# A change to a kernel

A Trainium2 kernel in raw Bass. Each change is traced through the code before it is run; then its result is given, and at the end why.

## The inputs

From the reference program:

~~~python
D_MODEL = 2048
BATCH = 1
SEQ = 256
DEPTH = 1
N_META = 16
CHUNK = 64
NORM_EPS = 1e-6
NEG_BIG = -1e30
F_FLOOR = 1e-12
BRANCH_WIDTH = 1024
N_BRANCH = 3
A_HEADS = 8
A_DK = 128
A_DV = BRANCH_WIDTH // A_HEADS
B_HEADS = 4
B_DQK = 128
B_DV = BRANCH_WIDTH // B_HEADS
B_CONV = 4
C_HEADS = 16
C_DH = BRANCH_WIDTH // C_HEADS
C_DECAY_RANK = 64
C_ICLR_RANK = 64
C_LN_EPS = 64e-5
SPLITS = (
    A_HEADS * A_DK, A_HEADS * A_DK, BRANCH_WIDTH, BRANCH_WIDTH,
    B_HEADS * B_DQK, B_HEADS * B_DQK, BRANCH_WIDTH, BRANCH_WIDTH,
    B_HEADS, B_HEADS, BRANCH_WIDTH,
    BRANCH_WIDTH, BRANCH_WIDTH, BRANCH_WIDTH, C_DECAY_RANK, C_ICLR_RANK,
    BRANCH_WIDTH,
    D_MODEL, D_MODEL, D_MODEL,
)
N_IN = sum(SPLITS)
C_SHIFT_WIDTH = 3 * BRANCH_WIDTH + C_DECAY_RANK + C_ICLR_RANK
_first_inputs = first_inputs
_narrow_inputs = first_inputs
DEPTH_2 = 2
D_MIX = 2 * D_MODEL
EPS = 1e-6
POOL_WIDTH = D_MIX // 4
POOL_WINDOWS = (2, 4, 8, 16)
POOL_GROUP = POOL_WIDTH // 4
def setup_inputs(seed=0):
    out = dict(first_inputs(seed))
    for name, value in second_inputs(seed + 1).items():
        if name != "x":
            out[name + "_2"] = value
    return out
def setup_inputs(seed=0):
    import zlib
    import numpy as np
    out = dict(_drawn_inputs(seed))
    spreads = {}
    factors = {'meta_tokens_2': 8.0,
     'pre_norm_w_2': 6.095,
     'post_norm_w_2': 8.0,
     'pool_scale_2': 8.0,
     'conv_b_2': 64.0,
     'dt_bias_2': 4.188,
     'a_log_2': 15.417,
     'd_skip_2': 64.0,
     'ssd_norm_w_2': 64.0}
    for name, (base, spread) in spreads.items():
        noise = np.random.default_rng([zlib.crc32(name.encode()), seed]).standard_normal(out[name].shape)
        drawn = base * np.exp(spread * noise) if base else spread * noise
        out[name] = jnp.asarray(drawn.astype(out[name].dtype))
    for name, factor in factors.items():
        out[name] = (out[name] * factor).astype(out[name].dtype)
    return out
~~~

## The kernel

This version passes the check below. Parts that the changes do not touch are left out, as marked.

~~~python
from contextlib import ExitStack
import numpy as np
import concourse.bass as bass
from concourse import mybir
ALU = mybir.AluOpType
ACT = mybir.ActivationFunctionType
F32 = mybir.dt.float32
U8 = mybir.dt.uint8
AX_X = mybir.AxisListType.X
P = 128
D = 2048
KT = D // P
SEQ, META = 256, 16
T = SEQ + META
# ... lines 15 to 35 left out
def shape_constants():
    eye = np.eye(P, dtype=np.float32)
    ones = np.ones((P, P), np.float32)
    blk = np.kron(np.eye(2, dtype=np.float32), np.ones((64, 64), np.float32))
# ... lines 40 to 52 left out
    floats = np.concatenate([eye, ones, blk, reset, small, causal, pick, inverse], axis=1)
# ... lines 54 to 56 left out
for _n, _w in (("eye", P), ("ones", P), ("blk", P), ("reset", T), ("small", N_SMALL * C), ("causal", P),
# ... lines 58 to 70 left out
def vector_columns(stacks):
    at = {}
    for g, stack in enumerate(stacks):
        row = 0
        for name, n in stack:
            at[name] = g * P + row
            row += n
# ... lines 78 to 84 stand in the diff
    out = []
    swaps = []
    for d in (128, 64):
        rot = d // 4
# ... lines 89 to 91 left out
        cos, sin, swap = np.ones((d, T), np.float32), np.zeros((d, T), np.float32), np.zeros((d, d), np.float32)
# ... lines 93 to 99 left out
        swaps.append(np.kron(np.eye(n, dtype=np.float32), swap))
    return np.concatenate(out + swaps, axis=1).astype(np.float32)
STACKS2 = []
for _n, _stack in enumerate(PV2):
    _row = 0
    for _name, _rows in _stack:
        STACKS2.append((_name, _rows, _n * P, _row))
# ... lines 107 to 111 left out
    def go(self, k=1):
        self.n += k
        return self.n
# ... lines 115 to 120 left out
def build(nc, ins, out):
# ... lines 122 to 124 left out
    with ctx:
# ... lines 126 to 133 left out
        G = sb("G", [P, 7, W8, T])
        tok = sb("tok", [P, 3072])
# ... lines 136 to 143 left out
        eye, ones, blk64, reset = const("eye"), const("ones"), const("blk"), const("reset")
# ... lines 145 to 150 left out
        def across(v, n=W8, width=T):
            return v.unsqueeze(2).to_broadcast([P, n, width])
# ... lines 153 to 158 left out
        S = {name: sem(name) for name in NAMES}
# ... lines 160 to 162 left out
        work_full, work_free = S["work_full"], S["work_free"]
        turn_full, turn_free = S["turn_full"], S["turn_free"]
        count = {e: Counts() for e in ("sp", "pe", "act", "dve", "pool")}
        tiles = {e: count[e]["tiles"] for e in ("sp", "pe", "act", "dve")}
        work = {e: count[e]["work"] for e in ("pe", "dve")}
        work["act"] = Turn()
        turns = {e: count[e]["turns"] for e in ("pe", "act")}
        uses = {"pe": [count["pe"][f"slot{s}"] for s in range(SLOTS)]}
        x_tok = [flat(G[:, i])[:, 0:D] for i in range(2)]
        m_tok = flat(G[:, 2])[0:META, 0:D]
        ssq, rstd3 = sm[:, 352:356], sm[:, 356:359]
# ... lines 174 to 179 stand in the diff
        def tbank(n):
            return bank[6 + (n - 1) % 2]
        last_use = [None] * SLOTS
        def slot_load(sp, s, src, k=KT, width=BLK):
# ... lines 184 to 202 left out
        def section_pe(pe, n, rhs, first=0):
            at = [u.go(n) - n for u in uses["pe"]]
            t0 = tiles["pe"].go(8 * n) - 8 * n
            with pe.Fori(0, n) as i:
                for s in range(SLOTS):
                    pe.wait_ge(w_loaded[s], i * 16 + 16 * (at[s] + 1))
                    for j in range(2):
                        pe.wait_ge(proj_free, i * 8 + (t0 + 2 * s + j + 1))
                        for k in range(KT):
                            mm = pe.matmul(bank[j][:, first:T], ring[:, s, k, j * P:(j + 1) * P], rhs[:, k, first:T],
                                           start=(k == 0), stop=(k == KT - 1))
                        mm.then_inc(proj_full, 1)
        def chasing_section_pe(pe, first, ready):
            for s in range(SLOTS):
                pe.wait_ge(w_loaded[s], 16 * uses["pe"][s].go())
                for j in range(2):
                    pe.wait_ge(proj_free, tiles["pe"].go())
                    for k in range(KT):
                        if s == j == 0:
                            ready(k)
                        mm = pe.matmul(bank[j][:, first:T], ring[:, s, k, j * P:(j + 1) * P], xnT[:, k, first:T],
                                       start=(k == 0), stop=(k == KT - 1))
                    mm.then_inc(proj_full, 1)
        def section_act(act, n, dst, function=ACT.Copy, scale=1.0, first=0):
            t0 = tiles["act"].go(8 * n) - 8 * n
            with act.Fori(0, n) as i:
                for j in range(8):
                    act.wait_ge(proj_full, i * 8 + (t0 + j + 1))
                    act.activation(dst[:, bass.ds(i * 8 + j, 1), first:T], bank[j % 2][:, first:T].unsqueeze(1), function,
                                   scale=scale).then_inc(proj_free, 1)
        SQ = float(D) ** -0.5
        def rms_act(act, src, squares, first=0):
            act.activation(squares[:, :, first:T], src[:, :, first:T], ACT.Square, scale=SQ).then_inc(S["rms_sq"], 1)
            rms_root_act(act, first)
        norm_uses = []
        def norm_bank(act):
            u = norm_uses[count["act"]["norms"].go() - 1]
            act.wait_ge(work_full, u)
            return wbank(u)
        def rms_root_act(act, first=0):
            row = sm[:, first:T]
            act.preload_act_table(ACT.Ln)
            act.activation(row, norm_bank(act)[:, first:T], ACT.Ln, bias=eps[:, 0:1]).then_inc(work_free, 1)
            act.drain()
            act.activation(row, row, ACT.Exp, scale=-0.5).then_inc(S["rms_rstd"], 1)
        def rms_pe(pe, squares, first=0):
            pe.wait_ge(S["rms_sq"], count["pe"]["rms_sq"].go())
            u = work["pe"].go()
            norm_uses.append(u)
            pe.wait_ge(work_free, u)
            b = wbank(work["pe"].n)
# ... lines 254 to 268 stand in the diff
            for k in range(KT):
                yield v.scalar_tensor_tensor(dst[:, k, first:T], src[:, k, first:T], gain[:, k:k + 1], sm[:, first:T],
                                             ALU.mult, ALU.mult)
            v.drain()
        NM = D // BLK // 2
# ... lines 274 to 303 left out
        def merge_pe(pe, b, y):
            pe.wait_ge(S["y_ready"], b + 1)
# ... lines 306 to 332 left out
        def sums_pe(pe, src, n, weights, per=1):
            for h in range(n):
                u = work["pe"].go()
                pe.wait_ge(work_free, u)
                for j in range(per):
                    mm = pe.matmul(wbank(u)[:, 0:T], weights, src[:, per * h + j, :], start=(j == 0), stop=(j == per - 1))
                mm.then_inc(work_full, 1)
        def silu_times(v, y, tmp, z, exps, count):
            v.wait_ge(exps, count)
# ... lines 342 to 359 left out
        tok3 = tok[:, 0:3072].rearrange("p (i c) -> p i c", i=3)
# ... lines 361 to 365 left out
        def hgrn_act(act):
            q, f = g[0], g[1]
            section_act(act, 1, q, first=META)
# ... lines 369 to 377 left out
            section_act(act, 1, g[3], first=META)
# ... lines 379 to 401 left out
            for h in range(8):
                u = work["act"].go()
                act.wait_ge(work_full, u)
                act.activation(g[4][:, h, :], wbank(u)[:, 0:T], ACT.Copy).then_inc(work_free, 1)
# ... lines 406 to 414 left out
        def hgrn_pe(pe):
# ... lines 416 to 425 left out
            for n, m in enumerate([0] + ENDS + [None]):
                pe.wait_ge(S["hg_m"], n + 1)
                kk, qq = (g[1], g[0]) if m == 0 else (g[2], g[2])
                for h in range(8):
                    u = work["pe"].go()
                    pe.wait_ge(work_free, u)
                    b = wbank(u)
# ... lines 433 to 449 left out
            for h in range(8):
                u = work["pe"].go()
                pe.wait_ge(work_free, u)
                b, c = wbank(u), slice(h * P, (h + 1) * P)
# ... lines 454 to 463 left out
            sums_pe(pe, g[5], 8, ones)
            gate_products(pe, (KT - 5 - len(ENDS) - 1) * KT - 12)
        def hgrn_dve(v):
# ... lines 467 to 509 left out
            def scores(n, m):
                for h in range(8):
                    u = work["dve"].go()
                    v.wait_ge(work_full, u)
                    b = wbank(u)
# ... lines 515 to 518 left out
                    else:
# ... lines 520 to 522 left out
                        v.copy_predicated(att[:, h], mask.unsqueeze(1).to_broadcast([P, 2, P]),
# ... lines 524 to 526 left out
            for n, m in enumerate(ENDS + [None]):
# ... lines 528 to 537 left out
                if m:
                    (pe_, po), (se, so) = halves(g[4], m), halves(g[5], m)
                    shape = [P] + list(po.shape[1:])
                    v.tensor_tensor(se, se, po[:, :, :, m - 1:m].to_broadcast(shape), ALU.add)
                    v.drain()
                    v.tensor_tensor(po, po, pe_[:, :, :, m - 1:m].to_broadcast(shape), ALU.add)
# ... lines 544 to 547 left out
            for h in range(8):
                u = work["dve"].go()
                v.wait_ge(work_full, u)
                v.tensor_scalar(g[2][:, h, :], wbank(u)[:, 0:T], 1.0 / P, EPS, ALU.mult, ALU.add).then_inc(work_free, 1)
# ... lines 552 to 561 left out
            v.nop().then_inc(S["y_ready"], 1)
# ... lines 563 to 588 left out
        def one_hot(rows, c):
            return eye[0:rows, c:c + 1].to_broadcast([rows, P])
# ... lines 591 to 599 left out
        def mlstm_pe(pe):
# ... lines 601 to 608 left out
            for i, (t0, n) in enumerate(TT):
                mm = pe.transpose(wbank(u)[0:n, 4 * i:4 * i + 4], ROWS[:, IG, t0:t0 + n], eye[0:4, 0:4])
# ... lines 611 to 613 left out
            for h in range(B_HEADS):
                for row in (GMAX, B_):
                    u = work["pe"].go()
                    pe.wait_ge(work_free, u)
                    pe.matmul(wbank(u)[:, 0:T], one_hot(4, h), ROWS[:, row, :], start=True, stop=True)\
# ... lines 619 to 621 left out
                for (at, t0), (_, n) in zip(E_AT, TT):
                    mm = pe.matmul(wbank(u)[0:n, at:at + T - t0], g[5][:, 4 + h, t0:t0 + n], g[5][:, h, t0:T],
# ... lines 624 to 628 left out
                for out_tile in range(3):
                    u = work["pe"].go()
                    pe.wait_ge(work_free, u)
                    for q, (q0, qn) in enumerate(TT):
                        for i in range(q + 1):
                            n = TT[i][1]
                            v0 = h * 256 + out_tile * P
                            lhsT = ones[0:n, :] if out_tile == 2 else tok3[0:n, i, v0:v0 + P]
                            at = E_AT[i][0] + q0 - E_AT[i][1]
                            mm = pe.matmul(wbank(u)[:, q0:q0 + qn], lhsT, sc[0:n, at:at + qn],
# ... lines 639 to 643 left out
            sums_pe(pe, g[4], B_HEADS, ones, per=2)
# ... lines 645 to 683 left out
        def mlstm_dve(v):
# ... lines 685 to 705 left out
            v.wait_ge(S["bias_in"], 32)
# ... lines 707 to 732 left out
            v.tensor_copy(gcol[:, 0:2, :], wbank(u)[:, 0:8].rearrange("p (i h) -> p i h", i=2)).then_inc(work_free, 1)
            v.drain()
            for h in range(B_HEADS):
# ... lines 736 to 745 left out
                v.tensor_copy(mt, wbank(u)[:, 0:T]).then_inc(work_free, 1)
# ... lines 747 to 752 left out
                v.tensor_tensor(sc[:, 0:416], wbank(u)[:, 0:416], sc[:, 0:416], ALU.mult).then_inc(work_free, 1)
# ... lines 754 to 766 left out
                for j in range(2):
                    v.tensor_tensor(g[4][:, 2 * h + j, :], wbank(un + j)[:, 0:T], mld, ALU.mult).then_inc(work_free, 1)
# ... lines 769 to 778 left out
            for h in range(B_HEADS):
                u = work["dve"].go()
                v.wait_ge(work_full, u)
                v.tensor_scalar(g[0][:, h, :], wbank(u)[:, 0:T], 1.0 / 256, EPS, ALU.mult, ALU.add).then_inc(work_free, 1)
# ... lines 783 to 796 left out
            v.nop().then_inc(S["y_ready"], 1)
# ... lines 798 to 813 left out
        first = flat(hT[:, 4:KT])
# ... lines 815 to 862 left out
        def rwkv_pe(pe):
            def use():
                u = work["pe"].go()
                pe.wait_ge(work_free, u)
                return wbank(u)
# ... lines 868 to 872 left out
            def both(out, lhsT, rhs, start=True, stop=True):
# ... lines 874 to 877 left out
            def pairs(out, lhsT, rhs, start=True, stop=True):
                for j in range(W8):
                    mm = both(out[:, C * j:C * (j + 1)], lhsT[:, j, :], rhs[:, j, :], start and (stop or j == 0),
# ... lines 881 to 896 left out
            b = use()
# ... lines 898 to 911 left out
            for q in range(4):
                for j in (2 * q, 2 * q + 1):
                    for src in (g[5], g[1]):
                        b = use()
                        for c in range(NC):
                            mm = both(b[:, P * c:P * (c + 1)], src[:, j, span(c)], G[:, 0:7:6, j, span(c)])
                        mm.then_inc(work_full, 1)
                b = use()
                for i in range(2):
                    for c in range(NC):
                        n = C * (NC * i + c)
                        mm = both(b[:, n:n + C], g[6][:, 2 * q + i, span(c)], g[5][:, 2 * q + i, span(c)])
# ... lines 924 to 926 left out
                if q == 0:
                    ready()
                    b = use()
                    for i in range(2):
                        mm = both(b[:, C * i:C * (i + 1)], lakM[:, i, :], vM[:, i, :])
                    mm.then_inc(work_full, 1)
            def offsets(i):
                m, q = STEPS[i]
                b = use()
                for n, lt, M, MT in step_blocks(q):
                    mm = both(b[:, C * n:C * (n + 1)], lt, M)
# ... lines 938 to 940 left out
            for i, (m, q) in enumerate(STEPS):
# ... lines 942 to 945 left out
                if m < RLEV[-1]:
                    b = use()
                    for n, lt, M, MT in step_blocks(q):
                        mm = both(b[:, C * n:C * (n + 1)], MT, y[:, n, :])
                    mm.then_inc(work_full, 1)
                b = use()
                for n, lt, M, MT in step_blocks(q):
                    mm = both(b[:, C * n:C * (n + 1)], y[:, n, :], MT)
                mm.then_inc(work_full, 1)
                if i == 18:
                    b = use()
                    for n in range(2):
                        mm = both(b[:, C * n:C * (n + 1)], invTM[:, n, :], rhsM[:, n, :])
                    mm.then_inc(work_full, 1)
                if i == 20:
                    pe.wait_ge(S["rk_tok"], 1)
                    for r in range(4):
                        b, rows = use(), slice(32 * r, 32 * r + 32)
# ... lines 964 to 969 left out
            for j in range(W8):
                b = use()
                for h in range(2):
                    mm = pe.matmul(b[64 * h:64 * h + 64, META:T], eye[0:16, 2 * j + h:2 * j + h + 1].to_broadcast([16, 64]),
# ... lines 974 to 976 left out
            for c in range(NC):
                b = use()
# ... lines 979 to 987 left out
                pairs(use(), invT[:, :, c, :], rhs_sb).then_inc(work_full, 1)
                if c + 1 < NC:
                    b = use()
# ... lines 991 to 996 left out
            def head_sums(src):
                pe.wait_ge(S["rk_act"], rk["pe"]["act"].go())
                for j in range(W8):
                    pe.matmul(use()[:, META:T], blk64, src[:, j, META:T], start=True, stop=True).then_inc(work_full, 1)
# ... lines 1001 to 1007 left out
            def wait():
                act.wait_ge(S["rk_in"], rk["act"]["in"].go())
# ... lines 1010 to 1072 left out
        def rwkv_dve(v):
            def full():
                u = work["dve"].go()
                v.wait_ge(work_full, u)
                return wbank(u)
# ... lines 1078 to 1091 left out
            sh = tok[:, 0:T]
# ... lines 1093 to 1148 left out
            v.memset(first[:, 0:1024], 0.0)
# ... lines 1150 to 1166 left out
            def grouped(b, at):
                return b[:, at:at + 32].rearrange("p (g s) -> p g s", g=2).unsqueeze(2).to_broadcast([P, 2, 4, META])
            def four(a):
                return a.rearrange("p g (n s) -> p g n s", n=4)
            def mask4(i):
                return small[:, i, :].rearrange("p (n s) -> p n s", n=4).unsqueeze(1).to_broadcast([P, 2, 4, META])
            def first_level(n, M, MT, lt):
                v.drain()
                v.tensor_tensor(MT, lt, rmask(LEV_T, n) if n == 2 else
                                small[:, LEV_T, :].unsqueeze(1).unsqueeze(1).to_broadcast([P, 2, NC, C]), ALU.mult)
# ... lines 1177 to 1186 left out
            both_masks = small[:, INCL_T:INCL_T + 2, :].rearrange("p w t -> p (w t)").unsqueeze(1).to_broadcast([P, NC, P])
# ... lines 1188 to 1205 left out
            for i, (m, q) in enumerate(STEPS):
# ... lines 1207 to 1216 left out
                if i == 20:
                    for r in range(4):
                        v.tensor_tensor(stateM[:, r:W8:4, :], blocks(full()[:, 0:2 * C]),
                                        chunk_decay[:, r:W8:4, 0:1].to_broadcast([P, 2, C]), ALU.mult).then_inc(work_free, 1)
# ... lines 1221 to 1224 left out
            for c in range(NC):
# ... lines 1226 to 1229 left out
                if c + 1 < NC:
# ... lines 1231 to 1233 left out
                    v.tensor_tensor(new, new, chunk_decay[:, :, c + 1:c + 2].to_broadcast([P, W8, C]), ALU.mult)
# ... lines 1235 to 1251 left out
            v.tensor_tensor(real(g[4]), real(g[4]), real(g[3]), ALU.mult)
            v.drain()
            v.nop().then_inc(S["y_ready"], 1)
        squares1 = G[:, 2:4].rearrange("p a b t -> p (a b) t")
# ... lines 1256 to 1267 stand in the diff
            pe.wait_ge(br_free, 12 * NM + 2)
            for name in ("meta", "own", "both"):
                pe.wait_ge(work_free, work["pe"].go())
                banks[name] = wbank(work["pe"].n)
                if name == "meta":
                    norm_uses.append(work["pe"].n)
            for t in range(KT):
# ... lines 1275 to 1279 left out
                    pe.matmul(bank[j][:, META:T], ring[:, s, k, j * P:(j + 1) * P], merged[:, k, META:T],
                              start=(k == 0), stop=False)
                if t == 0:
                    pe.wait_ge(S["x_back"], 32)
                for i in range(2):
# ... lines 1285 to 1292 stand in the diff
                    for k in range(KT):
                        mm = pe.transpose(b[:, k * META:(k + 1) * META], meta2[:, k * P:(k + 1) * P], eye[0:META, 0:META])
                    mm.then_inc(turn_full, 1)
                    pe.wait_ge(S["p2_in"], count["pe"]["p2_in"].go(16 * N_P2))
                    b = turn()
                    for n in range(2):
                        mm = pe.transpose(b[:, n * P:(n + 1) * P], tok[:, n * P:(n + 1) * P], eye)
                    mm.then_inc(turn_full, 1)
                if t == 8:
                    pe.wait_ge(S["meta_sq"], 1)
# ... lines 1303 to 1310 stand in the diff
                return tbank(turns["act"].n)
            for t in range(KT):
                act.wait_ge(proj_full, tiles["act"].go())
                act.activation(squares1[:, t, META:T], bank[t % 2][:, META:T], ACT.Square, scale=SQ).then_inc(S["rms_sq"], 1)
                act.activation(hT[:, t, META:T], bank[t % 2][:, META:T], ACT.Copy).then_inc(proj_free, 1)
                if t == 4:
                    b = turned()[:, 0:KT * META].rearrange("p (k t) -> p k t", t=META)
                    act.activation(squares1[:, :, 0:META], b, ACT.Square, scale=SQ).then_inc(S["meta_sq"], 1)
# ... lines 1319 to 1322 left out
                if t == 8:
# ... lines 1324 to 1326 left out
                    act.activation(row, row, ACT.Exp, scale=-0.5).then_inc(S["rms_rstd"], 1)
            act.preload_act_table(ACT.Ln)
            act.wait_ge(S["rows_in"], 1)
            act.activation(l_row[:, META:T], c_row[:, META:T], ACT.Ln)
            act.wait_ge(S["rows_in"], 2)
            act.activation(n_row[:, META:T], n_row[:, META:T], ACT.Ln, bias=eps[:, 0:1]).then_inc(S["rms_rstd"], 1)
            act.drain()
            act.activation(sm[:, META:T], l_row[:, META:T], ACT.Exp, scale=-0.5)
            act.wait_ge(S["rows_in"], 3)
# ... lines 1336 to 1341 stand in the diff
            xm = xnT[:, :, 0:META]
            v.tensor_tensor(xm, hT[:, :, 0:META], pre.unsqueeze(2).to_broadcast([P, KT, META]), ALU.mult)
            v.drain()
            rstd = count["dve"]["rms_rstd"]
# ... lines 1346 to 1351 stand in the diff
            v.drain()
            v.nop().then_inc(S["rows_in"], 1)
            v.reciprocal(n, c)
            v.drain()
            v.wait_ge(work_full, work["dve"].go())
            v.tensor_tensor(n, wbank(work["dve"].n)[:, META:T], n, ALU.mult).then_inc(work_free, 1)
            v.drain()
            v.nop().then_inc(S["rows_in"], 1)
            v.wait_ge(S["rms_rstd"], rstd.go())
            v.tensor_tensor(c, n, l_row[:, META:T], ALU.add)
            v.drain()
            v.nop().then_inc(S["rows_in"], 1)
            v.wait_ge(S["rms_rstd"], rstd.go())
            for k in range(KT):
                v.scalar_tensor_tensor(xnT[:, k, META:T], hT[:, k, META:T], gpre[:, k:k + 1], c, ALU.mult, ALU.mult)\
                 .then_inc(S["xn_ready"], 1)
# ... lines 1368 to 1396 left out
        exps = tok[:, 0:W8 * T].rearrange("p (a t) -> p a t", t=T)
# ... lines 1398 to 1406 left out
        vtok = tok[:, 0:768].rearrange("p (i c) -> p i c", i=3)
        probs = [tok[:, 768 + T * i:768 + T * (i + 1)] for i in range(3)]
        probsT = [tok[:, 1600 + PT_END * i:1600 + PT_END * (i + 1)] for i in range(2)]
# ... lines 1410 to 1414 left out
        squares = G[:, 0:2].rearrange("p a b t -> p (a b) t")
# ... lines 1416 to 1419 left out
        def vec2(name, n, at=0):
# ... lines 1421 to 1475 left out
        def layers_pool(pool):
            pool.dma_start(meta2, ins["meta_tokens_2"]).then_inc(S["meta2_in"], 16)
            for layer in range(LAYERS):
                c = count["pool"]
                pool.wait_ge(S["heads_done"], c["heads_done"].go())
                for name, n, at, r in STACKS2:
                    src = ins[name].flatten().rearrange("(r b) -> r b", b=P)
                    pool.dma_start(tok[r:r + n, at:at + P], src[bass.ds(layer * n, n), :]).then_inc(S["p2_in"], 16)
                pool.dma_start(bias2, ins["dt_bias_2"][bass.ds(layer, 1), :].rearrange("a n -> n a")).then_inc(S["p2_in"], 16)
                pool.dma_start(alog2, ins["a_log_2"][bass.ds(layer, 1), :].rearrange("a n -> n a")).then_inc(S["p2_in"], 16)
                pool.dma_start(skips, ins["d_skip_2"][bass.ds(layer, 1), :].to_broadcast([P, 32])).then_inc(S["p2_in"], 16)
# ... lines 1487 to 1501 left out
        def layers_pe(pe):
            def use():
                pe.wait_ge(work_free, work["pe"].go())
                return wbank(work["pe"].n)
# ... lines 1506 to 1508 left out
            def wait(name, k=1):
                pe.wait_ge(S[name], count["pe"][name].go(k))
            def section(n, first=0):
                at = [u.go(n) - n for u in uses["pe"]]
                t0 = tiles["pe"].go(8 * n) - 8 * n
                with pe.Fori(0, n) as i:
                    for s in range(SLOTS):
                        pe.wait_ge(w_loaded[s], i * 16 + (at[s] * 16 + 16))
                        for j in range(2):
                            pe.wait_ge(proj_free, i * 8 + (t0 + (2 * s + j + 1)))
                            project(bank[j][:, first:T], s, j * P, P, first).then_inc(proj_full, 1)
            def project(out_, s, c, m, first=0):
                for k in range(KT):
                    mm = pe.matmul(out_, ring[:, s, k, c:c + m], xnT[:, k, first:T], start=(k == 0), stop=(k == KT - 1))
                return mm
            def tile(s, c, m, first=0):
                pe.wait_ge(proj_free, tiles["pe"].go())
                b = bank[(tiles["pe"].n - 1) % 2]
                project(b[0:m, first:T], s, c, m, first).then_inc(proj_full, 1)
            def loaded(s):
                pe.wait_ge(w_loaded[s], 16 * uses["pe"][s].go())
            for layer in range(LAYERS):
                m0 = begin(layer)
                if layer:
                    wait("p2_in", 16 * N_P2)
                    b = turn()
                    for n in range(2):
                        mm = pe.transpose(b[:, n * P:(n + 1) * P], tok[:, n * P:(n + 1) * P], eye)
                    mm.then_inc(turn_full, 1)
                    rms_pe(pe, merged)
                chasing_section_pe(pe, 0, lambda k: wait("xn_ready"))
# ... lines 1540 to 1546 left out
                for j in range(W8):
                    b = use()
# ... lines 1549 to 1555 left out
                b = use()
# ... lines 1557 to 1562 left out
                for half in range(2):
# ... lines 1564 to 1570 left out
                    for gr in range(2 * half, 2 * half + 2):
                        b = use()
# ... lines 1573 to 1576 left out
                        def broadcast(h):
                            po = 32 * (h % 2)
                            hot = eye[po:po + 32, po + h:po + h + 1].to_broadcast([32, P])
                            pe.matmul(use()[:, m0:T], hot, cs_two[po:po + 32, 0, m0:T], start=True, stop=True)\
                              .then_inc(work_full, 1)
                        for pair in range(4):
# ... lines 1583 to 1588 left out
                            b = use()
# ... lines 1590 to 1608 left out
                for gr in range(4):
                    b = use()
                    for k in range(4):
                        mm = pe.matmul(b[:, m0:T], ones, (g[2], exps)[gr // 2][:, 4 * (gr % 2) + k, m0:T],
# ... lines 1613 to 1635 left out
                for dst, n, swap in ROPE_TILES:
                    for j in range(n):
                        r0 = 0 if dst is kv_k or dst is kv_i else m0
                        pe.matmul(use()[:, r0:T], swapA if swap == "A" else swapI, dst[:, j, r0:T], start=True, stop=True)\
# ... lines 1640 to 1643 left out
                b = use()
# ... lines 1645 to 1653 left out
                for t0, n in TQ[1:]:
                    for pair in range(8):
                        first, second = turn(), turn()
                        for po, b in ((0, first), (64, second)):
# ... lines 1658 to 1661 left out
                for h in range(8):
                    for t0, n in (TQ[i] for i in queries):
                        pe.matmul(use()[0:n, 0:t0 + n], q_[:, h, t0:t0 + n], kv_[:, h // 4, 0:t0 + n], start=True, stop=True)\
# ... lines 1665 to 1681 left out
                    b = use()
# ... lines 1683 to 1691 left out
                for s in range(SLOTS):
                    loaded(s)
                    for j in range(4):
                        pe.wait_ge(proj_free, tiles["pe"].go())
                        for k in range(W8):
# ... lines 1697 to 1706 stand in the diff
                    b = turn()
                    for jj in range(4):
                        mm = pe.transpose(b[:, jj * P:(jj + 1) * P], hT[:, 4 * q + jj, META + i * P:META + (i + 1) * P], eye)
                    mm.then_inc(turn_full, 1)
        def layers_act(act):
            def wait(name, k=1):
                act.wait_ge(S[name], count["act"][name].go(k))
# ... lines 1714 to 1716 left out
            def section(n, dst, first=0):
                t0 = tiles["act"].go(8 * n) - 8 * n
                with act.Fori(0, n) as i:
                    for j in range(8):
                        act.wait_ge(proj_full, i * 8 + (t0 + (j + 1)))
                        act.activation(dst[:, bass.ds(i * 8 + j, 1), first:T], bank[j % 2][:, first:T].unsqueeze(1), ACT.Copy)\
                           .then_inc(proj_free, 1)
            def tile(dst, m, first=0):
                act.wait_ge(proj_full, tiles["act"].go())
                act.activation(dst[:, first:T], bank[(tiles["act"].n - 1) % 2][0:m, first:T], ACT.Copy)\
# ... lines 1727 to 1730 left out
            for layer in range(LAYERS):
# ... lines 1732 to 1825 left out
                for k in range(KT):
                    wait("b2_in")
                    act.activation(squares[:, k, m0:T], xnT[:, k, m0:T], ACT.Square, scale=SQ).then_inc(S["rms_sq"], 1)
# ... lines 1829 to 1835 left out
        def layers_dve(v):
            def wait(name, k=1):
                v.wait_ge(S[name], count["dve"][name].go(k))
            def full():
                v.wait_ge(work_full, work["dve"].go())
                return wbank(work["dve"].n)
# ... lines 1842 to 1848 left out
            def across2(a, n, width=T):
                return a.unsqueeze(2).to_broadcast([P, n, width])
            def in_g(n):
                v.wait_ge(proj_free, tiles["dve"].go(n) + 2)
            ones_row = ones[:, 0:1]
            for layer in range(LAYERS):
                m0 = begin(layer)
                def on(a):
                    return a[:, :, m0:T]
                if layer:
                    wait("b2_act")
                    for done in rms_dve(v, hT, vec2("pre_norm_w_2", 16), xnT):
                        done.then_inc(S["xn_ready"], 1)
                for half in range(2):
                    v.tensor_copy(dskip[64 * half:64 * half + 64, :],
                                  skips[64 * half:64 * half + 64, :].rearrange("p (a two) -> p a two", two=2)[:, :, half])
                v.drain()
                in_g(16)
                for j in range(W8):
                    v.tensor_tensor_scan(rest[:, j, :], ones_row.to_broadcast([P, T]), g[0][:, j, :], 0.0, ALU.mult, ALU.add)
                v.drain()
                for i, w in enumerate((2, 4, 8, 16)):
                    s2, y2, x2 = rest[:, 2 * i:2 * i + 2], y_pool[:, 2 * i:2 * i + 2], g[0][:, 2 * i:2 * i + 2]
                    v.tensor_tensor(y2[:, :, w:T], s2[:, :, w:T], s2[:, :, 0:T - w], ALU.subtract)
                    v.tensor_tensor(y2[:, :, 0:w], s2[:, :, 0:w],
                                    const("inverse")[:, 0:w].unsqueeze(1).to_broadcast([P, 2, w]), ALU.mult)
# ... lines 1875 to 1881 left out
                for j in range(0, W8, 2):
                    v.wait_ge(work_full, work["dve"].go(2))
                    for jj in (j, j + 1):
                        v.scalar_tensor_tensor(y_pool[:, jj, m0:T], wbank(work["dve"].n - 1 + jj - j)[:, m0:T],
# ... lines 1886 to 1918 left out
                for t0, t1 in PARTS:
                    v.tensor_tensor_scan(cs[:, 0, t0:t1], ones_row[0:32].to_broadcast([32, t1 - t0]),
# ... lines 1921 to 1958 left out
                for half in range(2):
                    wait("b2_act")
                    for i, (t0, n) in enumerate(TT):
                        xt = tok3[0:n, i, :].rearrange("p (h d) -> p h d", d=64)
                        v.tensor_tensor(xt, xt, cols2[0:n, i, 16 * half:16 * half + 16].unsqueeze(2).to_broadcast([n, 16, 64]),
# ... lines 1964 to 2029 left out
                for i, (t0, n) in enumerate(TQ):
                    if i == 0:
                        continue
                    acc, work_row = scratch[0][:, 0:t0 + n], scratch[3][:, 0:t0 + n]
                    for h in range(16):
                        wait("relu_ready")
                        r = scratch[1 + h % 2][:, 0:t0 + n]
                        if h == 0:
                            v.tensor_scalar(acc, r, wcol[:, i, 0:1], None, ALU.mult)
                        else:
                            v.scalar_tensor_tensor(acc, r, wcol[:, i, h:h + 1], acc, ALU.mult, ALU.add)
# ... lines 2041 to 2043 left out
                    src = acc
# ... lines 2045 to 2077 left out
                    v.tensor_tensor(attn[:, h, m0:T], full()[:, m0:T], gate, ALU.mult).then_inc(work_free, 1)
                to("b2_pe")
                v.nop().then_inc(S["heads_done"], 1)
                tiles["dve"].go(16)
                for k in range(KT):
# ... lines 2083 to 2088 stand in the diff
                to("h_done")
        block = ctx.enter_context(nc.Block())
        @block.sync
        def _(sp):
            sp.dma_start(x_tok[0], x[0, 0:P, :]).then_inc(S["x0_in"], 16)
            sp.dma_start(fc[:, 0:P], ins["floats"][:, 0:P]).then_inc(S["eye_in"], 16)
            sp.dma_start(fc[:, P:FCW], ins["floats"][:, P:FCW]).then_inc(S["const_in"], 16)
# ... lines 2096 to 2104 left out
            sp.wait_ge(S["y_ready"], 2)
# ... lines 2106 to 2124 left out
        def _(pool):
            pool.memset(eps[:], EPS).then_inc(S["stack_zero"], 1)
            pool.memset(tok[:, 0:2 * P], 0.0).then_inc(S["stack_zero"], 1)
            pool.wait_ge(S["stack_zero"], 2)
            for n, stack in enumerate(PV1):
                row = 0
                for name, rows in stack:
                    src = ins[name].flatten().rearrange("(a b) -> a b", b=P)
                    pool.dma_start(tok[row:row + rows, n * P:(n + 1) * P], src).then_inc(S["stack_in"], 16)
                    row += rows
            for j, name in enumerate(("mlstm_ig_b", "mlstm_fg_b")):
                pool.dma_start(sm[0:4, 304 + j:305 + j], ins[name].rearrange("a n -> n a")).then_inc(S["bias_in"], 16)
            pool.wait_ge(S["rk_free"], 1)
            for i in range(2):
                pool.dma_start(x_tok[i], x[0, i * P:(i + 1) * P, :]).then_inc(S["x_back"], 16)
# ... lines 2140 to 2142 left out
        def _(pe):
            pe.wait_ge(S["eye_in"], 16)
            pe.wait_ge(S["stack_in"], 16 * sum(len(s) for s in PV1))
            for n in range(len(PV1)):
                mm = pe.transpose(bank[3][:, n * P:(n + 1) * P], tok[:, n * P:(n + 1) * P], eye)
            mm.then_inc(S["vectors_turned"], 1)
            pe.wait_ge(S["diag_ready"], 1)
# ... lines 2150 to 2162 left out
            pe.wait_ge(S["const_in"], 16)
# ... lines 2164 to 2189 left out
        def _(act):
# ... lines 2191 to 2193 left out
            act.dma_start(x_tok[1], x[0, P:2 * P, :]).then_inc(S["x1_in"], 16)
            act.dma_start(m_tok, meta).then_inc(S["m_in"], 16)
            act.preload_act_table(ACT.Ln)
            act.wait_ge(S["stack_zero"], 1)
            junk = flat(merged)
            act.wait_ge(S["m_in"], 16)
            act.activation(junk[0:META, 0:D], m_tok, ACT.Square, scale=SQ, accum_out=ssq[0:META, 3:4]).then_inc(S["x_sq"], 1)
            act.wait_ge(S["x0_in"], 16)
            act.drain()
            act.activation(junk[:, 0:D], x_tok[0], ACT.Square, scale=SQ, accum_out=ssq[:, 0:1]).then_inc(S["x_sq"], 1)
            act.wait_ge(S["x1_in"], 16)
            act.drain()
            act.activation(junk[:, 0:D // 2], x_tok[1][:, 0:D // 2], ACT.Square, scale=SQ, accum_out=ssq[:, 1:2])\
               .then_inc(S["x_sq"], 1)
            act.dma_start(flat(wk)[:, 0:8 * P], ins["levels"]).then_inc(S["levels_in"], 16)
            act.wait_ge(S["x_sum"], 1)
# ... lines 2210 to 2213 left out
            act.activation(rstd3[0:META, 2:3], ssq[0:META, 3:4], ACT.Exp, scale=-0.5).then_inc(S["x_rstd"], 1)
            act.wait_ge(S["vectors_turned"], 1)
            act.activation(pv[:], bank[3][:, 0:2 * P], ACT.Copy).then_inc(S["vectors_ready"], 1)
# ... lines 2217 to 2225 left out
        def _(v):
# ... lines 2227 to 2229 left out
            v.wait_ge(S["x1_in"], 16)
            sq = flat(xnT)[:, 0:D // 2]
            v.scalar_tensor_tensor(sq, x_tok[1][:, D // 2:D], 1.0 / D, x_tok[1][:, D // 2:D], ALU.mult, ALU.mult)
            v.drain()
            v.reduce_sum(ssq[:, 2:3], sq, AX_X)
            v.drain()
            v.wait_ge(S["x_sq"], 3)
            v.tensor_tensor(ssq[:, 1:2], ssq[:, 1:2], ssq[:, 2:3], ALU.add)
            v.drain()
            v.nop().then_inc(S["x_sum"], 1)
            v.wait_ge(S["eye_in"], 16)
            v.wait_ge(S["x_rstd"], 1)
# ... lines 2242 to 2245 left out
            v.nop().then_inc(S["diag_ready"], 1)
            v.wait_ge(S["vectors_ready"], 1)
# ... lines 2248 to 2251 left out
            v.wait_ge(S["const_in"], 16)
            v.wait_ge(S["levels_in"], 16)
# ... lines 2254 to 2262 left out
            v.tensor_tensor(gf2, gf, gf, ALU.mult)
# ... lines 2264 to 2287 left out
~~~

## The check

Each version is built for the chip and then run in the instruction-level simulator with its race detector on. The run must end, and the outputs must be finite and agree with the reference within bounds. A version can fail by a data race, a semaphore race, a deadlock, NaN or inf, wrong values, a read of memory that it has not written, or a refusal by the build. The simulator fills memory that was never written with NaN and refuses most reads of bytes that still belong to an earlier tile. The race detector takes semaphore waits and drains, with what follows from them, as order. Queue order serves between TensorE's matmuls and transposes, except in the row-tile case below; on another engine it does not order a compute instruction's write after an earlier compute instruction's read, whatever the distance. It also counts as data races, when nothing orders them, two engines on one PSUM bank and 32-partition quadrant, reads included; two matmuls from different row tiles of one tiling mode into one bank and quadrant; and two Pool instructions in which different Q7 cores both read or both write the same 16 partitions, the cores being counted from each operand's start partition. A wait on an engine's compute instruction covers its earlier compute instructions. Most reads of SBUF or PSUM bytes last written under another tensor's name are refused, padding included.

## Change 1, to the kernel above

~~~diff
--- before.py
+++ after.py
@@ -78,7 +78,7 @@
     return at
 NAMES = [f"w_loaded{s}" for s in range(SLOTS)] + """
 proj_full proj_free br_full br_free work_full work_free turn_full turn_free heads_done merge_done meta_sq meta_h
-const_in stack_in stack_zero x0_in x1_in m_in eye_in levels_in x_sq x_sum x_rstd diag_ready x_back bias_in vectors_turned vectors_ready rms_sq rms_rstd rows_in xn_ready y_ready
+const_in stack_in stack_zero x0_in x1_in m_in eye_in levels_in x_sq x_sum x_rstd diag_ready x_back bias_in vectors_turned vectors_ready rms_sq rms_acc rms_rstd rows_in xn_ready y_ready
 lb_in lb_exp tok_ready hg_exp hg_in hg_m ml_act ml_in ml_pe rk_act rk_in rk_pe rk_tok rk_free ups_in h_done z_used meta2_in p2_in pw_in rope_in ssd_done act_pe score_ready score_masked top_ready keep_ready relu_ready relu_used b2_act b2_in b2_pe out_ready out_done
 """.split()
 def rope_tables():
@@ -174,6 +174,7 @@
         diag = [flat(wk)[:, 1024 + P * i:1024 + P * (i + 1)] for i in range(3)]
         gf, gf2, gpre = (tok[:, 2816 + KT * i:2816 + KT * (i + 1)] for i in range(3))
         c_row, l_row, n_row = (tok[:, at:at + T] for at in (2304, 2032, 512))
+        acc_own, acc_both = (tok[:, at:at + T] for at in (1024, 1536))
         TOK_AT = [(META, P), (META + P, P), (0, META)]
         def wbank(n):
             return bank[2 + (n - 1) % 4]
@@ -254,15 +255,6 @@
             for k in range(KT):
                 mm = pe.matmul(b[:, first:T], ones, squares[:, k, first:T], start=(k == 0), stop=(k == KT - 1))
             mm.then_inc(work_full, 1)
-        def rms_tile_pe(pe, squares, k, first=0):
-            if k == 0:
-                pe.wait_ge(work_free, work["pe"].go())
-                norm_uses.append(work["pe"].n)
-            pe.wait_ge(S["rms_sq"], count["pe"]["rms_sq"].go())
-            mm = pe.matmul(wbank(work["pe"].n)[:, first:T], ones, squares[:, k, first:T],
-                           start=(k == 0), stop=(k == KT - 1))
-            if k == KT - 1:
-                mm.then_inc(work_full, 1)
         def rms_dve(v, src, gain, dst, first=0):
             work["dve"].go()
             v.wait_ge(S["rms_rstd"], count["dve"]["rms_rstd"].go())
@@ -1256,12 +1248,6 @@
         meta2 = flat(g[6])[0:META, 0:D]
         def block_end_pe(pe):
             banks = {}
-            def sums(k):
-                pe.wait_ge(S["rms_sq"], count["pe"]["rms_sq"].go())
-                for name, weights in (("own", ones), ("both", gf2[:, k:k + 1].to_broadcast([P, P]))):
-                    mm = pe.matmul(banks[name][:, META:T], weights, squares1[:, k, META:T], start=(k == 0), stop=(k == KT - 1))
-                    if k == KT - 1:
-                        mm.then_inc(work_full, 1)
             def turn():
                 pe.wait_ge(turn_free, turns["pe"].go())
                 return tbank(turns["pe"].n)
@@ -1285,8 +1271,6 @@
                     mm = pe.matmul(bank[j][:, META + i * P:META + (i + 1) * P], x_tok[i][:, t * P:(t + 1) * P], eye,
                                    start=False, stop=(i == 1))
                 mm.then_inc(proj_full, 1)
-                if t >= 2:
-                    sums(t - 2)
                 if t == 4:
                     pe.wait_ge(S["meta2_in"], 16)
                     b = turn()
@@ -1303,8 +1287,12 @@
                     for k in range(KT):
                         mm = pe.matmul(banks["meta"][:, 0:META], ones, squares1[:, k, 0:META], start=(k == 0), stop=(k == KT - 1))
                     mm.then_inc(work_full, 1)
-            sums(KT - 2)
-            sums(KT - 1)
+            pe.wait_ge(S["rms_acc"], count["pe"]["rms_acc"].go())
+            for name, acc in (("own", acc_own), ("both", acc_both)):
+                pe.matmul(banks[name][:, META:T], ones, acc[:, META:T], start=True, stop=False)
+            pe.wait_ge(S["rms_sq"], count["pe"]["rms_sq"].go(KT))
+            for name, weights in (("own", ones), ("both", gf2[:, KT - 1:KT].to_broadcast([P, P]))):
+                pe.matmul(banks[name][:, META:T], weights, squares1[:, KT - 1, META:T], start=False, stop=True)                  .then_inc(work_full, 1)
         def block_end_act(act):
             def turned():
                 act.wait_ge(turn_full, turns["act"].go())
@@ -1336,6 +1324,18 @@
             act.activation(c_row[:, META:T], c_row[:, META:T], ACT.Exp, scale=-0.5).then_inc(S["rms_rstd"], 1)
         def block_end_dve(v):
             tiles["dve"].go(KT)
+            def accumulate(t):
+                v.wait_ge(S["rms_sq"], count["dve"]["rms_sq"].go())
+                sq, own, both = squares1[:, t, META:T], acc_own[:, META:T], acc_both[:, META:T]
+                if t == 0:
+                    v.tensor_copy(own, sq)
+                    v.tensor_scalar(both, sq, gf2[:, 0:1], None, ALU.mult)
+                else:
+                    v.tensor_tensor(own, own, sq, ALU.add)
+                    v.scalar_tensor_tensor(both, sq, gf2[:, t:t + 1], both, ALU.mult, ALU.add)
+                v.drain()
+            for t in range(10):
+                accumulate(t)
             v.wait_ge(S["meta_h"], 1)
             pre = vec2("pre_norm_w_2", 16)
             v.tensor_tensor(gpre, gf, pre, ALU.mult)
@@ -1346,6 +1346,10 @@
             work["dve"].go()
             v.wait_ge(S["rms_rstd"], rstd.go())
             v.tensor_tensor(xm, xm, sm[:, 0:META].unsqueeze(1).to_broadcast([P, KT, META]), ALU.mult)
+            for t in range(10, KT - 1):
+                accumulate(t)
+            v.nop().then_inc(S["rms_acc"], 1)
+            count["dve"]["rms_sq"].go()
             r1, c, n = sm[:, META:T], c_row[:, META:T], n_row[:, META:T]
             v.wait_ge(work_full, work["dve"].go())
             v.tensor_scalar(c, wbank(work["dve"].n)[:, META:T], EPS, None, ALU.add).then_inc(work_free, 1)
@@ -1697,10 +1701,12 @@
                             mm = pe.matmul(bank[j % 2][:, m0:T], wide[:, s, k, j * P:(j + 1) * P], mix[SUB + k][:, m0:T],
                                            start=(k == 0), stop=(k == W8 - 1))
                         mm.then_inc(proj_full, 1)
-                        if 4 * s + j >= 2:
-                            rms_tile_pe(pe, squares, 4 * s + j - 2, m0)
-                for k in (KT - 2, KT - 1):
-                    rms_tile_pe(pe, squares, k, m0)
+                b = use()
+                norm_uses.append(work["pe"].n)
+                wait("rms_acc")
+                pe.matmul(b[:, m0:T], ones, acc_own[:, m0:T], start=True, stop=False)
+                wait("rms_sq", KT)
+                pe.matmul(b[:, m0:T], ones, squares[:, KT - 1, m0:T], start=False, stop=True).then_inc(work_full, 1)
             pe.wait_ge(S["h_done"], LAYERS)
             for i in range(2):
                 for q in range(4):
@@ -2083,6 +2089,16 @@
                     v.wait_ge(proj_full, tiles["dve"].go())
                     v.tensor_tensor(xnT[:, k, m0:T], xnT[:, k, m0:T], bank[k % 2][:, m0:T], ALU.add).then_inc(proj_free, 1)
                     to("b2_in")
+                    if k:
+                        wait("rms_sq")
+                        sq, own = squares[:, k - 1, m0:T], acc_own[:, m0:T]
+                        if k == 1:
+                            v.tensor_copy(own, sq)
+                        else:
+                            v.tensor_tensor(own, own, sq, ALU.add)
+                        v.drain()
+                v.nop().then_inc(S["rms_acc"], 1)
+                count["dve"]["rms_sq"].go()
                 for _ in rms_dve(v, xnT, vec2("post_norm_w_2", 16), xnT, m0):
                     pass
                 v.tensor_tensor(on(hT), on(hT), on(xnT), ALU.add)
~~~

### Trace

1. The diff, hunk by hunk.
- `NAMES` gains the semaphore `rms_acc`.
- `acc_own = tok[:, 1024:1296]` and `acc_both = tok[:, 1536:1808]` are new views.
- `rms_tile_pe` goes: 16 one-tile matmuls per layer, each behind one `rms_sq` step.
- In `block_end_pe`, `sums` and its calls go. Four matmuls replace them, behind `rms_acc` and `rms_sq` advanced by KT = 16.
- `block_end_dve` gains `accumulate(t)`, called for t = 0..9 and then 10..14, an `rms_acc` increment, and one `rms_sq` count without a wait.
- In `layers_pe`, the per-tile calls become one `use()`, two matmuls and two waits.
- In `layers_dve`, the tile loop gains a wait on `rms_sq` and a copy (k = 1) or an add per k >= 1, then come an `rms_acc` increment, and one `rms_sq` count without a wait.

2. Space and overlap in the block end. The rows in `tok` are `n_row` 512..784, `l_row` 2032..2304, `c_row` 2304..2576 and `gf`/`gf2`/`gpre` 2816..2864. The pool's `p2_in` loads take columns 0..256. The ranges 1024..1296 and 1536..1808 meet none of them. `squares1` is `G[:, 2:4]`, and `x_tok` lies in `G[:, 0:2]`. The tensor name remains `tok`, so no name changes. Earlier uses of these columns are partly left out. Closed for the printed users.

3. Are the new operands legal? `tensor_copy`, `tensor_scalar` with a `[P,1]` pointer, `tensor_tensor` and `scalar_tensor_tensor` act on fp32 SBUF at start partition 0. All inputs start in one quadrant, so the held/hang model of the Trainium skill's VectorE page has no A instruction here. The matmuls use `ones` or a broadcast of `gf2`, as the removed `sums` did, with T - META = 256 columns in the block end and `m0:T` in the layers, within one bank. Closed.

4. Arithmetic of the block end. `own` = sum of sq[0..14] per partition; `ones` sums it across partitions, then the second matmul adds tile 15. `both` = sum of gf2[:,t]*sq[t], with tile 15 weighted by `gf2[:, KT - 1:KT]` in the matmul. `start=True, stop=False` followed by `start=False, stop=True` lies in each name's own bank. The value equals the removed sum.

5. Same-engine hazards in `accumulate`. At t = 0, `own` and `both` are written, then `v.drain()`. At t = 1 both are read and rewritten in place, then drained. The last drain, at t = 14, precedes `v.nop().then_inc(S["rms_acc"], 1)`, so PE reads landed data. Closed by the drains.

6. Can the block end deadlock? DVE now needs `rms_sq` 1..10 before it reaches `meta_h`. ACT makes those at t = 0..9, each behind `proj_full`. ACT at t = 8 needs the meta sums, which PE issues at its own t = 8 after `meta_sq`, which ACT raised at t = 4. PE waits for `proj_free` from ACT. None of these printed waits is on the new DVE work. PE waits for `rms_acc` only after its loop; DVE raises that after the meta `rms_rstd`, which ACT makes at t = 8. Closed.

7. Values of `rms_sq` in the block end. ACT increments 16 times, to 16. DVE waits for 1..15 and counts the 16th silently: DVE count 16. PE goes by `go(KT)` to 16. The counts agree, taking no earlier increment; the printed first norm uses `x_sq` instead.

8. Layer 0. ACT runs `act.activation(squares[:, k, m0:T], ...).then_inc(S["rms_sq"], 1)` for k = 0..15, reaching 32. DVE at k = 1 waits for 17, which is squares[:, 0]. At k = 8 it waits for 24, squares[:, 7]; at k = 15 for 31, squares[:, 14]. The silent count brings it to 32. PE `wait("rms_sq", KT)` waits for 32. All agree.

9. Is `acc_own` free in the layer? It covers parts of `probs[0]` (768..1040) and `probs[1]` (1040..1312). DVE writes it after `v.tensor_tensor(attn[:, h, m0:T], full()[:, m0:T], ...)`, whose `work_full` wait follows PE's reads of the probabilities' transposes. The softmax's own lines are left out, but that product comes last. No fault is printed here.

10. Layer 1. Does anything else move `rms_sq`? PE runs `if layer: ... rms_pe(pe, merged)`, and `rms_pe` starts with `pe.wait_ge(S["rms_sq"], count["pe"]["rms_sq"].go())`. PE's count goes from 32 to 33. For that wait to be met before the layer's projections, an increment from 32 to 33 must come first; `rms_act` makes one, `act.activation(squares..., ACT.Square ...).then_inc(S["rms_sq"], 1)`. The tile squares of layer 1 come much later and depend on those projections. So the extra increment exists and the tile squares run 34..49.

11. Does DVE count that increment? In layer 1 DVE runs `for done in rms_dve(v, hT, ...)`. The body of `rms_dve` is `work["dve"].go()`, a wait on `rms_rstd`, the `scalar_tensor_tensor` loop and a drain. It takes no `rms_sq` count, and no hunk adds one at `if layer:`. The DVE count stays at 32.

12. The layer 1 tile loop by numbers. At k = 1 DVE waits for 33, already met by the `rms_act` increment, and reads squares[:, 0], whose increment is the 34th. At k = 8 it waits for 40, covering squares[:, 6], and reads squares[:, 7]. At k = 15 it waits for 47, covering squares[:, 13], and reads squares[:, 14].

13. Does something else order the read after ACT's write? ACT's square 0 waits for `b2_in`, raised by DVE; that orders ACT after DVE's add, not the reverse. DVE's `proj_full` wait for tile 1 comes from PE, whose matmul depends on `proj_free`, not on ACT's squares. PE waits for ACT's squares only after the whole loop, at 33 + 16 = 49. Nothing orders square k-1 before DVE's read. The engines run unsynchronised except by semaphores, as the Trainium skill's architecture overview states.

14. Does layer 1 exist? `DEPTH_2 = 2` in the inputs, and the code has `if layer:` and `for layer in range(LAYERS)`. The definition of `LAYERS` is left out, but a branch on a nonzero layer with slices `bass.ds(layer, 1)` fits two.

15. Weighing. The block end and layer 0 hold. In layer 1 the wait is one increment low, so DVE reads `squares` in G while ACT may be writing it. This is not a hang, since a low wait passes early, and the bytes were written before, so no unwritten read. Wrong values may follow, but the unordered read-write pair is present on every schedule. The forecast is a data race on `squares` between ACT and DVE in the second layer.

Verdict before the run: it fails with a data race (chance of passing: 5 in 100).

### Result

The version failed with a data race.

~~~text
RaceCondition: Single-core race (core 0)
READ(G) without proper synchronization with prior op WRITE(G) which is Activation instruction #866, but this READ is only synchronized with Activation instructions through #865.
Prior Instruction I-14123 : ACT Activation wait:S[b2_in]>=139 out=[dt.float32@G_set+16:[[15232, 128], [1, 256]]] in=[dt.float32@xnT_set+16:[[4352, 128], [1, 256]], 0, 0.02209708691207961, 0] func=ActivationFunctionType.Square  update:S[rms_sq]++1
Current Instruction I-19228 : DVE TensorCopy wait:S[rms_sq]>=33 out=[dt.float32@tok_set+1040:[[3072, 128], [1, 256]]] in=[dt.float32@G_set+16:[[15232, 128], [1, 256]]] 
~~~

## Trying a fix

Steps 10 to 13 found this fault: DVE's `S[rms_sq]>=33` is layer 1's first tile wait, and ACT #866 the unsynchronised write of `squares[:, 0]`. The repair must count the pre-norm's increment on DVE, once, under `if layer:`, shifting every tile wait to 34..48.

~~~diff
--- before.py
+++ after.py
@@ -1864,4 +1864,5 @@
                 if layer:
                     wait("b2_act")
+                    count["dve"]["rms_sq"].go()
                     for done in rms_dve(v, hT, vec2("pre_norm_w_2", 16), xnT):
                         done.then_inc(S["xn_ready"], 1)
~~~

In layer 1 DVE's count now goes from 32 to 33 before the tiles, so k = 1 waits for 34 and k = 15 for 48; the silent step gives 49, PE's own last value. Layer 0 is untouched. No deadlock follows, since ACT's square k-1 needs only a `b2_in` already raised. The risk left is that the pre-norm's left-out ACT lines raise `rms_sq` otherwise, or a hidden overlap in `tok`; both look unlikely. Chance of passing: 90 in 100.

The patched version passed the check.

The patch cures the fault: the run confirms that one counted step under `if layer:` puts each layer 1 tile wait on the square it reads, and that these waits, of which the highest is 48, leave no deadlock. It shows nothing about a chip, where the patched version was not run. All of the change is kept and no order is added beyond the square read. The forecast's trust in left-out ACT lines was borne out. No other printed place needs mending.

## Why change 1 failed

The deciding rule comes from the check: the detector takes semaphore waits as order, and a wait on an engine's compute instruction covers that instruction and its earlier compute instructions, so a wait one step low leaves the latest square uncovered.

Before the change no DVE line read the tile squares. PE alone did, and its count included the `merged` step.

A chip could be harmed too: the Trainium skill's architecture overview says engines synchronise only through semaphores, so values that ACT has not yet replaced could enter the sum (not run).

The trace in hindsight. The verdict before the run was right. Steps 10 to 12 decided it, and they hold.

Step 15's "The block end and layer 0 hold" was not fully proved, since steps 2 and 9 rested on left-out lines, but the patched version bears it out in the simulator. Step 14 took the second layer from `DEPTH_2 = 2`, with `LAYERS` left out; the wait in the message settles it. Step 10 inferred the extra increment from PE's wait, since the layer's ACT lines are left out; the patched version's pass agrees with it.

To carry over. When a new engine starts waiting on a semaphore by a running count, list every increment, in every branch, that comes before the one it needs, including ones that engine does not use, and count each of them in the value it waits for: here the increment present only in later layers made the wait one low.
